# A change to a kernel

A Trainium2 kernel in raw Bass. Each change is traced through the code before it is run; then its result is given, and at the end why.

## The inputs

From the reference program:

~~~python
D_MODEL = 2048
BATCH = 1
SEQ = 256
DEPTH = 2
HEAD_DIM = 128
A_HEADS = 8
A_WIDTH = A_HEADS * HEAD_DIM
DILATED_BRANCHES = ((128, 1), (512, 4), (2048, 16))
A_QBLOCK = 128
B_WIDTH = D_MODEL - A_WIDTH
B_GROUP = 16
B_GROUPS = B_WIDTH // B_GROUP
B_STATE = 64
DT_MIN = 1e-3
DT_MAX = 1e-1
C_HEADS = D_MODEL // HEAD_DIM
C_WIDTH = C_HEADS * HEAD_DIM
GRID_W = 64
NA_ROWS_MAX = 8
NA_COLS = 16
T5_BUCKETS = 32
T5_MAX_DISTANCE = 1024
D_FF = 4 * D_MODEL
RMS_EPS = 1e-6
NEG_INF = -1e30
N_EVEN = (DEPTH + 1) // 2
N_ODD = DEPTH // 2
kernel_name = "hybrid_dilated_s5_neighbourhood_encoder"
_drawn_inputs = setup_inputs
def setup_inputs(seed: int = 0) -> dict:
    key = jax.random.key(seed)
    ks = jax.random.split(key, 22)
    f32 = jnp.float32
    nrm = lambda k, shape, sc: (jax.random.normal(k, shape, f32) * sc)
    lam_im_init = jnp.pi * jnp.arange(B_STATE, dtype=f32)
    return {
        "x": nrm(ks[0], (BATCH, SEQ, D_MODEL), 1.0),
        "t5_bias": nrm(ks[1], (T5_BUCKETS, A_HEADS), 0.5),
        "ab_w_in": nrm(ks[2], (N_EVEN, D_MODEL, 3 * A_WIDTH + B_WIDTH), D_MODEL ** -0.5),
        "ab_w_out": nrm(ks[3], (N_EVEN, A_WIDTH + B_WIDTH, D_MODEL), (A_WIDTH + B_WIDTH) ** -0.5),
        "s5_lam_re": -0.5 + nrm(ks[4], (N_EVEN, 2, B_GROUPS, B_STATE), 0.01),
        "s5_lam_im": lam_im_init + nrm(ks[5], (N_EVEN, 2, B_GROUPS, B_STATE), 0.01),
        "s5_log_step": jax.random.uniform(ks[6], (N_EVEN, 2, B_GROUPS), f32,
                                          minval=math.log(DT_MIN), maxval=math.log(DT_MAX)),
        "s5_b_re": nrm(ks[7], (N_EVEN, B_GROUPS, B_STATE, B_GROUP), (2 * B_GROUP) ** -0.5),
        "s5_b_im": nrm(ks[8], (N_EVEN, B_GROUPS, B_STATE, B_GROUP), (2 * B_GROUP) ** -0.5),
        "s5_c_re": nrm(ks[9], (N_EVEN, 2, B_GROUPS, B_GROUP, B_STATE), (2 * B_STATE) ** -0.5),
        "s5_c_im": nrm(ks[10], (N_EVEN, 2, B_GROUPS, B_GROUP, B_STATE), (2 * B_STATE) ** -0.5),
        "s5_d": nrm(ks[11], (N_EVEN, B_WIDTH), 1.0),
        "s5_w_glu": nrm(ks[12], (N_EVEN, B_WIDTH, B_WIDTH), B_WIDTH ** -0.5),
        "c_w_qkv": nrm(ks[13], (N_ODD, D_MODEL, 3 * C_WIDTH), D_MODEL ** -0.5),
        "c_w_out": nrm(ks[14], (N_ODD, C_WIDTH, D_MODEL), C_WIDTH ** -0.5),
        "c_rpb": nrm(ks[15], (N_ODD, C_HEADS, 2 * NA_ROWS_MAX - 1, 2 * NA_COLS - 1), 0.5),
        "norm_mix": 1.0 + nrm(ks[16], (DEPTH, D_MODEL), 0.02),
        "norm_mlp": 1.0 + nrm(ks[17], (DEPTH, D_MODEL), 0.02),
        "mlp_w1": nrm(ks[18], (DEPTH, D_MODEL, D_FF), D_MODEL ** -0.5),
        "mlp_w2": nrm(ks[19], (DEPTH, D_FF, D_MODEL), D_FF ** -0.5),
        "norm_final": 1.0 + nrm(ks[20], (D_MODEL,), 0.02),
    }
def setup_inputs(seed=0):
    import zlib
    import numpy as np
    out = dict(_drawn_inputs(seed))
    spreads = {}
    factors = {'s5_lam_re': 8.0,
     's5_b_re': 3.516,
     's5_b_im': 3.508,
     's5_c_re': 3.501,
     's5_c_im': 3.49,
     'norm_mix': 6.109,
     'norm_final': 2.842}
    for name, (base, spread) in spreads.items():
        noise = np.random.default_rng([zlib.crc32(name.encode()), seed]).standard_normal(out[name].shape)
        drawn = base * np.exp(spread * noise) if base else spread * noise
        out[name] = __import__('jax').numpy.asarray(drawn.astype(out[name].dtype))
    for name, factor in factors.items():
        out[name] = (out[name] * factor).astype(out[name].dtype)
    return out
~~~

## The kernel

This version passes the check below. Parts that the changes do not touch are left out, as marked.

~~~python
from contextlib import ExitStack
import numpy as np
import concourse.bass as bass
from concourse import mybir
F32 = mybir.dt.float32
F32R = mybir.dt.float32r
ALU = mybir.AluOpType
ACT = mybir.ActivationFunctionType
AX_X = mybir.AxisListType.X
P = 128
D = 2048
T = 256
KT = D // P
HD = 128
HA = 8
HC = 16
FF = 4 * D
QUARTER = FF // 4
CH = 16
NST = 64
# ... lines 21 to 23 left out
NT = NPAIR // PT
GRID_W = 64
ROWS = T // GRID_W
RPB_ROWS, RPB_COLS = 15, 31
RPB_PAD = 127
# ... lines 29 to 31 left out
BLK = 256
SUBK = 4
RAWK = 8
# ... lines 35 to 63 left out
SMALL_STEPS = 42
def at_head(o, h, part):
    return o[:, h, part, :] if isinstance(h, int) else o[:, bass.ds(h, 1), part, :].rearrange("p o t -> p (o t)")
def build(nc, ins, out):
    ctx = ExitStack()
    KB = 1024
    arena = (nc.sbuf_base + 31) // 32 * 32
    def at(name, shape, off, dt=F32):
        return nc.alloc_sbuf_tensor_at(name, shape, dt, offset=arena + int(off))
    with ctx:
        def sem(name):
            return ctx.enter_context(nc.semaphore(name))
# ... lines 76 to 81 stand in the diff
        ident = at("ident", [P, P], 116 * KB)
        ones = at("ones", [P, P], 116.5 * KB)
        gcol = at("gcol", [P, 88], 117 * KB)
# ... lines 85 to 90 stand in the diff
        v_a = at("v_a", [P, 2, HA * HD], U0 + 16 * KB)
        u = at("u", [P, NT, T], U0 + 24 * KB)
        bt = at("bt", [P, NT, 2, P], U0 + 32 * KB)
        fmat = at("fmat", [P, 2, 2, NPAIR, 2 * CH], U0 + 40 * KB)
# ... lines 95 to 104 left out
        neg_a = at("neg_a", [P, 2, T], U0 + 42 * KB)
        pt_a = at("pt_a", [P, 2, 2, 2, T], U0 + 44 * KB, F32R)
        qk_s = at("qk_s", [P, 3, 2, 2, T], U0 + 52 * KB, F32R)
# ... lines 108 to 117 stand in the diff
        ctmp = at("ctmp", [P, 2, 2, P], U0 + 74.25 * KB)
        rpbw = at("rpbw", [HC, 7, RPB_PAD], U0 + 76.75 * KB)
        nrm = at("nrm", [P, 4, T], U0 + 80.75 * KB)
# ... lines 121 to 123 left out
        hid = at("hid", [P, KT, 2, T], U0, F32R)
# ... lines 125 to 127 left out
        o_c = at("o_c", [P, HC, 2, T], U0 + 24 * KB, F32R)
# ... lines 129 to 132 left out
        xfin = at("xfin", [P, KT, T], U0)
        outs = at("outs", [P, 8, 512], U0 + 16 * KB)
        psum = ctx.enter_context(nc.psum_tensor("psum", [P, 8, 512], F32))
# ... lines 136 to 143 stand in the diff
        ones_set = sem("ones_set")
        rpb_zero, rpb_in, rpb_out = sem("rpb_zero"), sem("rpb_in"), sem("rpb_out")
        t5_out = sem("t5_out")
# ... lines 147 to 151 left out
        x_tr = sem("x_tr")
        x_ready = sem("x_ready")
        g_tr, g_ready = sem("g_tr"), sem("g_ready")
        t5_mm, t5_ev = sem("t5_mm"), sem("t5_ev")
        sq_done, ssum_done = sem("sq_done"), sem("ssum_done")
        norm_mm, norm_std, norm_rstd = sem("norm_mm"), sem("norm_std"), sem("norm_rstd")
        nrm_done = sem("nrm_done")
        act_hi, act_ready = sem("act_hi"), sem("act_ready")
        resid_sum = sem("resid_sum")
        relu_sum, relu_sq, hid_hi, hid_ready = sem("relu_sum"), sem("relu_sq"), sem("hid_hi"), sem("hid_ready")
        step_v = sem("step_v")
        step_a = sem("step_a")
        par_tr, par_ready = sem("par_tr"), sem("par_ready")
        b_tr, bt_ready = sem("b_tr"), sem("bt_ready")
# ... lines 166 to 206 left out
        def _(sp):
            def load_bias_c(h, b):
                for r in range(ROWS):
                    skew = bass.AP(tensor=rpb_dram.tensor, offset=(3 - r) * RPB_PAD + GRID_W - 1,
                                   ap=[[7 * RPB_PAD, HC], [HC * 7 * RPB_PAD - 1, GRID_W], [RPB_PAD, ROWS], [1, GRID_W]])
                    src = skew[bass.ds(h, 1)].rearrange("o p r c -> (o p) r c")
# ... lines 213 to 223 stand in the diff
                        sp.dma_start(raw[:, r % 4], src).then_inc(raw_in[r % 4], 16)
                    continue
                if j0 == J_QKV1:
                    sp.wait_ge(rpb_out, 16)
                if j0 == J_QKV1:
                    with sp.Fori(0, n // 6) as i:
                        for p in range(12):
                            block, piece = p // 2, p % 4
                            if p % 6 == 4:
                                sp.wait_ge(sc_sum, i * 4 + (HA + p // 6 * 2))
                                for b in range(2):
                                    load_bias_c(i * 4 + (p // 6 * 2 + b), b)
                            sp.wait_ge(lo_done, i * 24 + (4 * j0 + 2 * p - 6))
                            src = wk[:, RAWK * (p % 2):RAWK * (p % 2 + 1),
                                     bass.ds(i * (2 * BLK) + (block % 3 * D + block // 3 * BLK), BLK)]
                            sp.dma_start(raw[:, piece], src).then_inc(raw_in[piece], 16)
                    continue
                with sp.Fori(0, n // 2) as i:
                    for piece in range(4):
                        sp.wait_ge(lo_done, i * 8 + (4 * j0 + 2 * piece - 6))
                        if j0 == J_GLU:
                            src = wk[:, :, bass.ds(i * (4 * BLK) + piece * BLK, BLK)]
                        else:
                            src = wk[:, RAWK * (piece % 2):RAWK * (piece % 2 + 1),
                                     bass.ds(i * (2 * BLK) + piece // 2 * BLK, BLK)]
                        sp.dma_start(raw[:, piece], src).then_inc(raw_in[piece], 16)
            for g in range(8):
                sp.wait_ge(fin_ev, g + 1)
                sp.dma_start(out[0, (g % 2) * P:(g % 2 + 1) * P, (g // 2) * 512:(g // 2 + 1) * 512],
                             outs[:, g]).then_inc(out_done, 16)
            sp.wait_ge(out_done, 16 * 8)
        @block.gpsimd
        def _(pool):
            pchain = [0]
            def link(instruction):
                pchain[0] += 1
                instruction.then_inc(pool_step, 1)
                pool.wait_ge(pool_step, pchain[0])
            nc.gpsimd.memset(ones[:], 1.0).then_inc(ones_set, 1)
            nc.gpsimd.memset(eps_c, EPS).then_inc(ones_set, 1)
            nc.gpsimd.memset(bnat[:], 0.0).then_inc(b_zero, 1)
            nc.gpsimd.memset(rpbw[:], 0.0).then_inc(rpb_zero, 1)
            def norm_squares(n):
                for kt in range(KT):
                    pool.wait_ge(x_ready, X_BEFORE[n] + kt + 1)
# ... lines 269 to 285 stand in the diff
                return t[:, i].rearrange("p d g b -> p (d g) b")
            def angle_add(t, dst, a, b, n, into=None):
                ca, sa = rot(t, 0)[:, :, a:a + n], rot(t, 1)[:, :, a:a + n]
                cb = rot(t, 0)[:, :, b:b + 1].to_broadcast([P, 2 * NPAIR, n])
                sb_ = rot(t, 1)[:, :, b:b + 1].to_broadcast([P, 2 * NPAIR, n])
# ... lines 291 to 310 left out
            link(nc.gpsimd.tensor_tensor(c16, c16, tmp, ALU.subtract))
            link(nc.gpsimd.tensor_tensor(s16, s8, c8, ALU.mult))
            link(nc.gpsimd.tensor_tensor(s16, s16, s16, ALU.add))
            for n, count in ((1, 1), (2, 2), (4, 3)):
                angle_add(tab1, n + 1, 1, n, count)
            angle_add(tab1, None, 4, 4, 1, into=[par[:, 1 + k].rearrange("p d g -> p (d g)").unsqueeze(2) for k in range(2)])
            pool.wait_ge(rpb_out, 16)
            pool.wait_ge(f_ready, 4 * NT)
            HT = T // 2
            def table_low(m):
                if m >= 2 * NPAIR:
                    return
                pair, d = m // 2, m % 2
# ... lines 324 to 334 left out
                nc.gpsimd.tensor_tensor(co[:, 0:HT], co[:, 0:HT], so[:, HT:T], ALU.subtract).then_inc(tab_low, 1)
                nc.gpsimd.tensor_tensor(so[:, 0:HT], so[:, 0:HT], co[:, HT:T], ALU.add).then_inc(tab_low, 1)
            table_low(0)
            for m in range(2 * NPAIR):
# ... lines 339 to 341 left out
                nc.gpsimd.tensor_tensor(co[:, HT:T], co[:, HT:T], turned[:, 0], ALU.subtract).then_inc(tcs_done, 1)
                nc.gpsimd.tensor_tensor(so[:, HT:T], so[:, HT:T], turned[:, 1], ALU.add).then_inc(tcs_done, 1)
                pool.wait_ge(tcs_done, 2 * (m + 1))
                pool.wait_ge(bu_copied, m // 2 * 2 + 2)
                nc.gpsimd.tensor_tensor(pm[:, m % 4], pm[:, m % 4],
                                        co.unsqueeze(1).to_broadcast([P, 2, T]), ALU.mult).then_inc(pm_done, 1)
            pool.wait_ge(mask_in, 32)
            for h in range(HA):
                pool.wait_ge(bias_in[h % 2], 32 * (h // 2 + 1))
                nc.gpsimd.tensor_tensor(bias_a[:, h % 2], bias_a[:, h % 2], neg_a[:], ALU.add).then_inc(bias_masked, 1)
# ... lines 352 to 354 left out
            norm_low(2)
            pool.wait_ge(mask_in, 48)
            for h in range(HC):
                pool.wait_ge(bias_in[h % 2], 32 * HA // 2 + 64 * (h // 2 + 1))
                nc.gpsimd.tensor_tensor(bias_c[:, h % 2], bias_c[:, h % 2], neg_c[:], ALU.add).then_inc(bias_masked, 1)
            norm_squares(3)
            norm_low(3)
# ... lines 362 to 394 stand in the diff
                jp = (j0 + jb) % 2
                piece = 2 * jp + s // 2
                if s % 2 == 0:
                    a.wait_ge(raw_in[piece], raw_uses(i, j0, jb))
                if not (isinstance(i, int) and j0 + 2 * i + jb == 0):
                    a.wait_ge(subs_used, i * 8 + (4 * (j0 + jb) + s - 3))
                nc.scalar.activation(whl[:, s, :, 0, :], raw[:, piece, SUBK * (s % 2):SUBK * (s % 2 + 1), :],
                                     ACT.Copy).then_inc(hi_done, 1)
            def take_halves(i, j0, jb, glu_group=None):
# ... lines 404 to 407 left out
                for n in range(2):
                    if t + n >= 2:
                        a.wait_ge(tiles_out, i * 4 + (t + n - 1))
                    nc.scalar.activation(half[:, n], psum[:, banks + n, T:2 * T], ACT.Copy).then_inc(half_done, 1)
            def block_step(i, j0, jb, last=False):
                high(i, j0, jb, 3)
                if not last:
# ... lines 415 to 427 stand in the diff
                    block_step(i, j0, 0)
                    block_step(i, j0, 1)
# ... lines 430 to 450 stand in the diff
                                     ACT.Copy).then_inc(bt_ready, 1)
            for j in range(1, 4):
                block_step(0, j, 0)
            def take_bu(pair):
# ... lines 455 to 457 left out
                for m in (2 * pair, 2 * pair + 1):
                    if m >= 4:
                        a.wait_ge(y_mm, m - 3)
                    nc.scalar.activation(pm[:, m % 4].rearrange("p i t -> p (i t)"), psum[:, 4 + pair % 2, :],
                                         ACT.Copy).then_inc(bu_copied, 1)
            def table_turn(m):
# ... lines 464 to 471 left out
                for dst, src, by in ((tcs[:, m % 4, 0, T // 2:T], co, c128), (turned[:, 0], so, s128),
                                     (tcs[:, m % 4, 1, T // 2:T], so, c128), (turned[:, 1], co, s128)):
                    nc.scalar.activation(dst, src, ACT.Copy, scale=by).then_inc(tab_turned, 1)
            a.wait_ge(rpb_out, 16)
# ... lines 476 to 504 left out
            def exps(hh, b, ss, sums):
                a.wait_ge(sc_max, hh + 1)
                for qt in range(2):
                    extra = {"accum_out": stat[:, b, 1, qt:qt + 1]} if sums else {}
                    nc.scalar.activation(ss[:, b, qt], ss[:, b, qt], ACT.Exp,
                                         bias=stat[:, b, 0, qt:qt + 1], **extra).then_inc(exp_done, 1)
# ... lines 511 to 544 left out
            def glu_half(jb, g):
                take_halves(0, J_GLU + jb, 0, glu_group=g)
                for n in range(2):
                    f = 4 * jb + 2 * g + n
                    a.wait_ge(tiles_out, tile0(J_GLU + jb) + 2 * g + n + 1)
                    nc.scalar.activation(ysum[:, n], ysum[:, n], ACT.Tanh, scale=0.5).then_inc(glu_tanh, 1)
            high(0, J_GLU, 0, 3)
            for g in range(8):
                if g < 7:
                    high(0, J_GLU + 1 + g // 4, 0, g % 4)
                head_step(g)
                if g % 2:
                    glu_half(g // 4, g // 2 % 2)
            head_step(8)
            for f in range(NT):
# ... lines 560 to 569 stand in the diff
                    h = turn * 4 + (2 * pair + b)
                    out_high(h + HA, b, at_head(o_c, h, 0))
            def qkv_blocks(turn, first=False):
                t3 = turn * 3
                for jb in range(6):
                    pair, kind = jb // 3, jb % 3
                    high(t3, J_QKV1, jb, 3)
# ... lines 577 to 591 left out
            for s in range(3):
                high(0, J_OUT1, 1, s)
                if s == 0:
                    for b in range(2):
                        probs_high(HA + HC - 2 + b, b, pt_c)
                if s == 2:
                    outs_high_c(4, -1)
# ... lines 599 to 608 stand in the diff
        @block.vector
        def _(v):
            vchain = [0]
            def link(instruction):
                vchain[0] += 1
                instruction.then_inc(step_v, 1)
                v.wait_ge(step_v, vchain[0])
            def ts(dst, src, c0, c1, op0=ALU.mult, op1=ALU.add):
                return nc.vector.tensor_scalar(dst, src, c0, c1, op0, op1)
            def tt(dst, s0, s1, op):
                return nc.vector.tensor_tensor(dst, s0, s1, op)
            def stt(dst, s0, c, s1, op0, op1):
                return nc.vector.scalar_tensor_tensor(out=dst, in0=s0, scalar=c, in1=s1, op0=op0, op1=op1)
            R = [rows[:, k] for k in range(16)]
            v.wait_ge(rows_in, 16 * 5)
            link(nc.vector.tensor_scalar(R[0], R[0], -1e-4, None, ALU.min))
            v.wait_ge(step_a, 1)
            link(nc.vector.tensor_scalar(R[2], R[1], lstep, None, ALU.mult))
            link(ts(R[4], R[2], 1.0 / TWO_PI, MAGIC))
            link(nc.vector.tensor_scalar(R[4], R[4], MAGIC, None, ALU.subtract))
# ... lines 629 to 670 stand in the diff
                jp = (j0 + jb) % 2
                piece = 2 * jp + s // 2
                v.wait_ge(hi_done, i * 8 + (4 * (j0 + jb) + s + 1))
                tt(whl[:, s, :, 1, :], raw[:, piece, SUBK * (s % 2):SUBK * (s % 2 + 1), :],
                   whl[:, s, :, 0, :].bitcast(F32), ALU.subtract).then_inc(lo_done, 1)
            def tile_sum(i, j0, jb, n, dst, glu_group=None):
# ... lines 677 to 679 left out
                tt(dst, psum[:, banks + n, 0:T], half[:, n], ALU.add).then_inc(tiles_out, 1)
# ... lines 681 to 686 left out
            def residual(x0):
                def evac(i, j0, jb):
                    v.wait_ge(x_ready, i * 4 + (x0 + 2 * jb))
                    for n in range(2):
                        tile_sum(i, j0, jb, n, ysum[:, n])
                    for n in range(2):
                        v.wait_ge(tiles_out, i * 4 + (tile0(j0 + jb) + n + 1))
                        dst = x[:, bass.ds(i * 4 + (2 * jb + n), 1), :].rearrange("p o t -> p (o t)")
                        tt(dst, dst, ysum[:, n], ALU.add).then_inc(x_ready, 1)
                return evac
            def squared_relu(h0):
                def evac(i, j0, jb):
# ... lines 699 to 706 left out
                    for n in range(2):
                        v.wait_ge(tiles_out, i * 4 + (tile0(j0 + jb) + n + 1))
                        stt(hsq[:, n], ysum[:, n], 0.0, ysum[:, n], ALU.max, ALU.mult).then_inc(relu_sq, 1)
# ... lines 710 to 712 left out
                    for n in range(2):
                        v.wait_ge(hid_hi, at_[n])
                        tt(dst(n, 1), hsq[:, n], dst(n, 0).bitcast(F32), ALU.subtract).then_inc(hid_ready, 1)
                return evac
            def block_step(i, j0, jb, evac, last=False):
                low(i, j0, jb, 3)
                if not last:
                    for s in range(3):
                        low(i, j0, jb + 1, s)
                evac(i, j0, jb)
            def loop_blocks(j0, n, evac, first=False, last=False):
                if first:
                    block_step(0, j0, 0, evac)
                    block_step(0, j0, 1, evac)
                with v.Fori(1 if first else 0, n // 2 - (1 if last else 0)) as i:
                    block_step(i, j0, 0, evac)
                    block_step(i, j0, 1, evac)
                if last:
# ... lines 731 to 739 stand in the diff
                    else:
                        dst = nrm[:, kt % 4]
                        if kt >= 4:
                            v.wait_ge(act_ready, KT * n + kt - 3)
                    stt(dst, x[:, kt], gcol[:, gains + kt:gains + kt + 1], rstd[:], ALU.mult, ALU.mult) \
                        .then_inc(nrm_done, 1)
# ... lines 746 to 753 stand in the diff
            pv_ = psum[:, 4, :].rearrange("p (k r g) -> p k r g", k=4, g=2)
            zi_ = psum[:, 5, 0:P].rearrange("p (r g) -> p r g", g=2)
            for g in range(2):
                s_ = slice(NST * g, NST * (g + 1))
                nc.vector.tensor_copy(par[s_].rearrange("p k d r -> p k (d r)"), pv_[s_, 0:3, :, g]).then_inc(par_ready, 1)
            for g in range(2):
                s_ = slice(NST * g, NST * (g + 1))
                zr = pv_[s_, 3, :, g].rearrange("p (d r) -> p d r", d=2)
                zi = zi_[s_, :, g].rearrange("p (d r) -> p d r", d=2)
# ... lines 763 to 768 stand in the diff
            for c in range(2 * NT):
                d, t = c // NT, c % NT
                v.wait_ge(c_tr, c + 1)
                if c:
                    v.wait_ge(f_ready, 2 * c)
                src = psum[:, 4 + c % 2, 0:2 * P].rearrange("p (i r c) -> p i r c", i=2, c=CH)
                for k in range(2):
                    z = zt[:, d, k:k + 2, PT * t:PT * (t + 1), :].rearrange("p i r g -> p i (r g)")
                    tt(ctmp[:, k].rearrange("p i (r c) -> p i r c", c=CH), src,
                       z.unsqueeze(3).to_broadcast([P, 2, 2 * PT, CH]), ALU.mult).then_inc(c_mul, 1)
                for k in range(2):
                    v.wait_ge(c_mul, 2 * c + k + 1)
                    tt(fmat[:, d, k, PT * t:PT * (t + 1), :].rearrange("p r c -> p (r c)"),
                       ctmp[:, k, 0], ctmp[:, k, 1], ALU.add).then_inc(f_ready, 1)
            block_step(0, 3, 0, u_store)
            def terms(m):
                pair, d, sl = m // 2, m % 2, m % 4
                add, sub = (ALU.add, ALU.subtract) if d == 0 else (ALU.subtract, ALU.add)
                cosine, sine = [tcs[:, sl, k].unsqueeze(1).to_broadcast([P, 2, T]) for k in range(2)]
                return pair, d, sl, add, sub, cosine, sine
            def times_sine(m):
                pair, d, sl, add, sub, cosine, sine = terms(m)
                v.wait_ge(pm_done, m + 1)
                tt(p2[:, m % 2], psum[:, 4 + pair % 2].rearrange("p (i t) -> p i t", i=2)[:, ::-1], sine, ALU.mult).then_inc(sin_in, 1)
            def into_frame(m):
                pair, d, sl, add, sub, cosine, sine = terms(m)
                v.wait_ge(sin_in, m + 1)
                tt(pm[:, sl, 0], pm[:, sl, 0], p2[:, m % 2, 0], add).then_inc(frame_in, 1)
                tt(pm[:, sl, 1], pm[:, sl, 1], p2[:, m % 2, 1], sub).then_inc(frame_in, 1)
            def scan(m):
                pair, d, sl, add, sub, cosine, sine = terms(m)
# ... lines 800 to 805 left out
            def out_products(m):
                pair, d, sl, add, sub, cosine, sine = terms(m)
# ... lines 808 to 812 left out
            def out_of_frame(m):
                pair, d, sl, add, sub, cosine, sine = terms(m)
# ... lines 815 to 867 left out
            def probs(hh, b, ss, cnt):
                v.wait_ge(exp_done, hh * 2 + 2)
                if cnt is not None:
                    for qt in range(2):
                        nc.vector.scalar_tensor_tensor(out=ss[:, b, qt], in0=ss[:, b, qt], scalar=1.0,
                                                       in1=cnt[:, qt], op0=ALU.mult, op1=ALU.mult,
                                                       accum_out=stat[:, b, 1, qt:qt + 1]).then_inc(cnt_done, 1)
# ... lines 875 to 994 left out
            block_step(0, J_OUT1, 1, evac_out1)
            with v.Fori(1, 4) as i:
                block_step(i, J_OUT1, 0, evac_out1)
                block_step(i, J_OUT1, 1, evac_out1)
            norm(3, 48)
            mlp(J_MLP1, 112, 64, True)
# ... lines 1001 to 1021 stand in the diff
                t = tile0(j0 + jb)
                if t >= 4:
                    pe.wait_ge(tiles_out, i * 4 + (t - 2))
                for s in range(4):
                    pe.wait_ge(lo_done, i * 8 + (4 * (j0 + jb) + s + 1))
                    for k in range(SUBK):
# ... lines 1028 to 1030 left out
                        for n in range(2):
# ... lines 1032 to 1041 left out
                            last = pe.matmul(bank[:, 0:T], *little, start=False, stop=final, skip_group_check=True)
                    last.then_inc(subs_used, 1)
                    if between:
                        between(s)
            def by_count(semaphore, base, group=2):
                def ready(kt):
                    if kt % group == 0:
                        pe.wait_ge(semaphore, base + kt + group)
                return ready
            def nothing(kt):
                pass
            def loop_blocks(j0, n, operand, ready, token_major=False):
# ... lines 1054 to 1072 stand in the diff
                for k in range(4):
                    t, i = 2 * g + k // 2, k % 2
                    last = pe.transpose(psum[:, 6 + g % 2, k * P:(k + 1) * P],
# ... lines 1076 to 1082 stand in the diff
                d, t = c // NT, c % NT
                if c >= 2:
                    pe.wait_ge(c_mul, 2 * (c - 1))
                for i in range(2):
                    last = pe.transpose(psum[:, 4 + c % 2, i * P:(i + 1) * P],
                                        cnat[:, d, i, t].rearrange("p w s -> p (w s)"), ident[:])
                last.then_inc(c_tr, 1)
            block_mm(0, 3, 0, act, nothing)
            def s5_in(pair):
# ... lines 1092 to 1098 left out
                for i in range(2):
                    last = pe.matmul(psum[:, 4 + pair % 2, i * T:(i + 1) * T], bt[r, t, i, :], u[r, t, :],
                                     start=True, stop=True)
                last.then_inc(bu_done, 1)
            def s5_out(m):
# ... lines 1104 to 1110 left out
                for i in range(2):
                    last = pe.matmul(psum[r, 6 + t % 2, 0:T], fmat[:, d, i, pair, :], pm[:, m % 4, i],
# ... lines 1113 to 1126 left out
            def exact(dst, products):
                for c, (w, m) in enumerate(products):
                    for p, (wp, mp) in enumerate(((0, 0), (0, 1), (1, 0))):
                        last = pe.matmul(dst, w(wp), m(mp), start=(c == 0 and p == 0),
                                         stop=(c == len(products) - 1 and p == 2), skip_group_check=True)
                return last
            def scores(hh, b, q, k):
                if not (isinstance(hh, int) and hh < 2):
                    pe.wait_ge(sc_sum, hh - 1)
                for qt in range(2):
                    last = exact(psum[:, 4 + b, qt * T:(qt + 1) * T],
                                 [(lambda part: q(part)[:, qt * P:(qt + 1) * P], k)])
                last.then_inc(sc_mm, 1)
            def transposes(hh, b, ss):
# ... lines 1141 to 1143 left out
                for kt in range(2):
                    for qt in range(2):
                        last = pe.transpose(psum[:, 6 + b, kt * T + qt * P:kt * T + (qt + 1) * P],
# ... lines 1147 to 1161 left out
            for g in range(8):
# ... lines 1163 to 1167 left out
                for k in range(SUBK):
                    kt = SUBK * (s % 2) + k
                    pe.wait_ge(y_split, kt + 1)
                    for n in range(2):
# ... lines 1172 to 1175 left out
                        last = pe.matmul(bank[:, 0:T], whl[:, s, k, 1, cols], act[:, NT + kt, 0, :],
# ... lines 1177 to 1230 left out
            heads_ready = by_count(o_ready, HA, 2)
# ... lines 1232 to 1234 left out
                block_mm(i, J_OUT1, 0, o_c, nothing)
                block_mm(i, J_OUT1, 1, o_c, nothing)
            mlp(J_MLP1, 3, 64)
            norm(4)
            for g in range(8):
                q4, tt_ = g // 2, g % 2
                pe.wait_ge(nrm_done, 4 * KT + 4 * q4 + 4)
                if g >= 4:
                    pe.wait_ge(fin_ev, g - 3)
                for k in range(4):
                    last = pe.transpose(psum[:, g % 4, k * P:(k + 1) * P],
                                        xfin[:, 4 * q4 + k, tt_ * P:(tt_ + 1) * P], ident[:])
                last.then_inc(fin_tr, 1)
# ... lines 1248 to 1271 left out
def kernel(**inputs):
# ... lines 1273 to 1276 left out
    ins = {name: nc.dram_tensor(f"in_{name}", a.shape, F32, kind="ExternalInput").ap() for name, a in arrays.items()}
# ... lines 1278 to 1281 left out
~~~

## The check

Each version is built for the chip and then run in the instruction-level simulator with its race detector on. The run must end, and the outputs must be finite and agree with the reference within bounds. A version can fail by a data race, a semaphore race, a deadlock, NaN or inf, wrong values, a read of memory that it has not written, or a refusal by the build. The simulator fills memory that was never written with NaN and refuses most reads of bytes that still belong to an earlier tile.

## Change 1, to the kernel above

~~~diff
--- before.py
+++ after.py
@@ -76,6 +76,7 @@
         raw = at("raw", [P, 4, RAWK, BLK], 0)
         whl = at("whl", [P, 4, SUBK, 2, BLK], 32 * KB, F32R)
         x = at("x", [P, KT, T], 64 * KB)
+        xn = at("xn", [P, 2, D], 64 * KB)
         act = at("act", [P, KT, 2, T], 80 * KB, F32R)
         half = at("half", [P, 2, T], 112 * KB)
         ysum = at("ysum", [P, 2, T], 114 * KB)
@@ -85,6 +86,7 @@
         small = at("small", [P, 64], 117.5 * KB)
         eps_c = small[:, 0:1]
         lstep = small[:, 1:2]
+        tok = small[:, 2:6]
         stat = small[:, 8:32].rearrange("p (a k q) -> p a k q", a=2, k=6)
         U0 = 118 * KB
         qk_a = at("qk_a", [P, 2, HA, T], U0)
@@ -108,10 +110,10 @@
         v_s = at("v_s", [P, 3, 2, T], U0 + 64 * KB, F32R)
         cnat = at("cnat", [P, 2, 2, NT, 2, NST], U0)
         rows = at("rows", [P, 16, 2 * NST], U0 + 16 * KB)
-        t5sb = at("t5sb", [HA, 512], U0 + 24 * KB)
-        t5tab = at("t5tab", [32, HA], U0 + 26 * KB)
-        onehot = at("onehot", [32, 512], U0 + 27 * KB)
-        grow = at("grow", [88, P], U0 + 29 * KB)
+        t5sb = at("t5sb", [HA, 512], U0 + 32 * KB)
+        t5tab = at("t5tab", [32, HA], U0 + 34 * KB)
+        onehot = at("onehot", [32, 512], U0 + 35 * KB)
+        grow = at("grow", [88, P], U0 + 37 * KB)
         xin = at("xin", [P, 2, D], U0 + 40 * KB)
         bnat = at("bnat", [P, 2, NPAIR, 2 * CH], U0 + 56 * KB)
         zt = at("zt", [P, 2, 3, NPAIR, 2], U0 + 72.75 * KB)
@@ -136,8 +138,10 @@
         t5_dram = nc.dram_tensor("t5_rel", [P, HA, 512], F32).ap()
         rpb_dram = nc.dram_tensor("rpb_pad", [GRID_W, HC, 7 * RPB_PAD], F32).ap()
         raw_in = [sem(f"raw_in{s}") for s in range(4)]
-        x_in = sem("x_in")
-        small_in = sem("small_in")
+        x_in = [sem("x_in0"), sem("x_in1")]
+        ident_in, gain_in, t5_in = sem("ident_in"), sem("gain_in"), sem("t5_in")
+        tok_sq, tok_std, tok_inv, xn_done = sem("tok_sq"), sem("tok_std"), sem("tok_inv"), sem("xn_done")
+        xn_tr = sem("xn_tr")
         rows_in = sem("rows_in")
         b_in, c_in = sem("b_in"), sem("c_in")
         b_zero = sem("b_zero")
@@ -213,11 +217,13 @@
                     dst = bias_c[GRID_W * (r % 2):GRID_W * (r % 2 + 1), b, r // 2, :]
                     sp.dma_start(dst.rearrange("p (r c) -> p r c", r=ROWS), src).then_inc(bias_in[b], 16)
             for tt in range(2):
-                sp.dma_start(xin[:, tt, :], ins["x"][0, tt * P:(tt + 1) * P, :]).then_inc(x_in, 16)
+                sp.dma_start(xin[:, tt, :], ins["x"][0, tt * P:(tt + 1) * P, :]).then_inc(x_in[tt], 16)
             for j0, n, w in STREAM:
                 wk = w.rearrange("(k p) n -> p k n", p=P)
                 if j0 == 0:
                     for r in range(2 * n):
+                        if r == 1:
+                            sp.wait_ge(rows_in, 16 * 5)
                         if r >= 4:
                             sp.wait_ge(lo_done, 2 * r - 6)
                         src = wk[:, RAWK * (r % 2):RAWK * (r % 2 + 1), r // 2 * BLK:(r // 2 + 1) * BLK]
@@ -269,17 +275,15 @@
                     if kt == 0:
                         nc.gpsimd.tensor_tensor(ssum[:], x[:, 0], x[:, 0], ALU.mult).then_inc(ssum_done, 1)
                         continue
-                    pool.wait_ge(ssum_done, KT * n + kt)
+                    pool.wait_ge(ssum_done, KT * (n - 1) + kt)
                     nc.gpsimd.tensor_tensor(sq[:], x[:, kt], x[:, kt], ALU.mult).then_inc(sq_done, 1)
-                    pool.wait_ge(sq_done, (KT - 1) * n + kt)
+                    pool.wait_ge(sq_done, (KT - 1) * (n - 1) + kt)
                     nc.gpsimd.tensor_tensor(ssum[:], ssum[:], sq[:], ALU.add).then_inc(ssum_done, 1)
             def norm_low(n):
                 for kt in range(KT):
                     pool.wait_ge(act_hi, KT * n + kt + 1)
                     nc.gpsimd.tensor_tensor(act[:, kt, 1, :], nrm[:, kt % 4, :], act[:, kt, 0, :].bitcast(F32),
                                             ALU.subtract).then_inc(act_ready, 1)
-            norm_squares(0)
-            norm_low(0)
             pool.wait_ge(par_ready, 2)
             pool.wait_ge(bt_ready, 4)
             def rot(t, i):
@@ -362,33 +366,27 @@
             norm_squares(4)
         @block.scalar
         def _(a):
-            a.dma_start(ident[:], ins["c_ident"]).then_inc(small_in, 16)
-            a.dma_start(onehot[:], ins["c_onehot"]).then_inc(small_in, 16)
-            a.dma_start(t5tab[:], ins["t5_bias"]).then_inc(small_in, 16)
-            a.dma_start(grow[0:32, :], ins["norm_mix"].rearrange("l (k p) -> (l k) p", p=P)).then_inc(small_in, 16)
-            a.dma_start(grow[32:64, :], ins["norm_mlp"].rearrange("l (k p) -> (l k) p", p=P)).then_inc(small_in, 16)
-            a.dma_start(grow[64:80, :], ins["norm_final"].rearrange("(k p) -> k p", p=P)).then_inc(small_in, 16)
-            a.dma_start(grow[80:88, :], ins["s5_d"][0].rearrange("(k p) -> k p", p=P)).then_inc(small_in, 16)
+            a.dma_start(ident[:], ins["c_ident"]).then_inc(ident_in, 16)
+            a.dma_start(grow[0:32, :], ins["norm_mix"].rearrange("l (k p) -> (l k) p", p=P)).then_inc(gain_in, 16)
+            a.dma_start(grow[32:64, :], ins["norm_mlp"].rearrange("l (k p) -> (l k) p", p=P)).then_inc(gain_in, 16)
+            a.dma_start(grow[64:80, :], ins["norm_final"].rearrange("(k p) -> k p", p=P)).then_inc(gain_in, 16)
+            a.dma_start(grow[80:88, :], ins["s5_d"][0].rearrange("(k p) -> k p", p=P)).then_inc(gain_in, 16)
             for twice in range(2):
                 cols = slice(NST * twice, NST * (twice + 1))
                 a.dma_start(rows[:, 0, cols], ins["s5_lam_re"][0].rearrange("d g s -> (d g) s")).then_inc(rows_in, 16)
                 a.dma_start(rows[:, 1, cols], ins["s5_lam_im"][0].rearrange("d g s -> (d g) s")).then_inc(rows_in, 16)
             a.dma_start(lstep, ins["s5_log_step"].rearrange("a d (g o) -> (a d g) o", o=1)).then_inc(rows_in, 16)
-            a.wait_ge(b_zero, 1)
-            for i, name in enumerate(("s5_b_re", "s5_b_im")):
-                src = ins[name][0].rearrange("(r g) s c -> g s r c", g=2)
-                for g in range(2):
-                    a.dma_start(bnat[g * NST:(g + 1) * NST, i, :, g * CH:(g + 1) * CH], src[g]).then_inc(b_in, 16)
-            a.wait_ge(rpb_zero, 1)
-            a.dma_start(rpbw[:, :, 48:48 + RPB_COLS], ins["c_rpb"][0, :, 4:11, :]).then_inc(rpb_in, 16)
-            for d in range(2):
-                for i, name in enumerate(("s5_c_re", "s5_c_im")):
-                    src = ins[name][0, d].rearrange("(t g) c s -> (g c) t s", g=8)
-                    for twice in range(2):
-                        a.dma_start(cnat[:, d, i, :, twice, :], src).then_inc(c_in, 16)
-            a.wait_ge(rpb_in, 16)
-            a.dma_start(rpb_dram.rearrange("r h n -> h r n"), rpbw[:].rearrange("h r n -> h (r n)").unsqueeze(1)
-                        .to_broadcast([HC, GRID_W, 7 * RPB_PAD])).then_inc(rpb_out, 16)
+            a.wait_ge(ones_set, 2)
+            for tt in range(2):
+                a.wait_ge(x_in[tt], 16)
+                nc.scalar.activation(xn[:, tt], xin[:, tt], ACT.Square, accum_out=tok[:, tt:tt + 1]).then_inc(tok_sq, 1)
+            a.wait_ge(tok_sq, 2)
+            nc.scalar.activation(tok[:, 0:2], tok[:, 0:2], ACT.Sqrt, bias=eps_c, scale=1.0 / D).then_inc(tok_std, 1)
+            a.wait_ge(rows_in, 16 * 5)
+            nc.scalar.activation(lstep, lstep, ACT.Exp).then_inc(step_a, 1)
+            a.wait_ge(step_v, 1)
+            a.wait_ge(step_a, 1)
+            nc.scalar.activation(rows[:, 3], rows[:, 0], ACT.Exp, scale=lstep).then_inc(step_a, 1)
             def raw_uses(i, j0, jb):
                 return i * 16 + 16 * ((j0 + jb) // 2 + 1)
             def high(i, j0, jb, s):
@@ -415,13 +413,13 @@
                     for s in range(3):
                         high(i, j0, jb + 1, s)
                 take_halves(i, j0, jb)
-            def norm(n, base):
-                a.wait_ge(norm_mm, n + 1)
+            def norm(n):
+                a.wait_ge(norm_mm, n)
                 nc.scalar.activation(rstd[:], psum[:, 7, 0:T], ACT.Sqrt, bias=eps_c, scale=1.0 / D).then_inc(norm_std, 1)
                 if n == 4:
                     return
                 for kt in range(KT):
-                    a.wait_ge(nrm_done, KT * n + kt + 1)
+                    a.wait_ge(nrm_done, KT * (n - 1) + kt + 1)
                     nc.scalar.activation(act[:, kt, 0, :], nrm[:, kt % 4, :], ACT.Copy).then_inc(act_hi, 1)
             def loop_blocks(j0, n, first=False, last=False):
                 with a.Fori(1 if first else 0, n // 2 - (1 if last else 0)) as i:
@@ -430,21 +428,37 @@
                 if last:
                     block_step(n // 2 - 1, j0, 0)
                     block_step(n // 2 - 1, j0, 1, last=True)
-            a.wait_ge(rows_in, 16 * 5)
-            nc.scalar.activation(lstep, lstep, ACT.Exp).then_inc(step_a, 1)
-            a.wait_ge(step_v, 1)
-            a.wait_ge(step_a, 1)
-            nc.scalar.activation(rows[:, 3], rows[:, 0], ACT.Exp, scale=lstep).then_inc(step_a, 1)
+            for s in range(3):
+                high(0, 0, 0, s)
+            a.dma_start(onehot[:], ins["c_onehot"]).then_inc(t5_in, 16)
+            a.dma_start(t5tab[:], ins["t5_bias"]).then_inc(t5_in, 16)
+            a.wait_ge(b_zero, 1)
+            for i, name in enumerate(("s5_b_re", "s5_b_im")):
+                src = ins[name][0].rearrange("(r g) s c -> g s r c", g=2)
+                for g in range(2):
+                    a.dma_start(bnat[g * NST:(g + 1) * NST, i, :, g * CH:(g + 1) * CH], src[g]).then_inc(b_in, 16)
+            a.wait_ge(rpb_zero, 1)
+            a.dma_start(rpbw[:, :, 48:48 + RPB_COLS], ins["c_rpb"][0, :, 4:11, :]).then_inc(rpb_in, 16)
+            for d in range(2):
+                for i, name in enumerate(("s5_c_re", "s5_c_im")):
+                    src = ins[name][0, d].rearrange("(t g) c s -> (g c) t s", g=8)
+                    for twice in range(2):
+                        a.dma_start(cnat[:, d, i, :, twice, :], src).then_inc(c_in, 16)
+            a.wait_ge(rpb_in, 16)
+            a.dma_start(rpb_dram.rearrange("r h n -> h r n"), rpbw[:].rearrange("h r n -> h (r n)").unsqueeze(1)
+                        .to_broadcast([HC, GRID_W, 7 * RPB_PAD])).then_inc(rpb_out, 16)
+            for kt in range(KT):
+                a.wait_ge(xn_tr, kt // 2 + 1)
+                if kt == 0:
+                    a.wait_ge(g_ready, 1)
+                nc.scalar.activation(act[:, kt, 0, :], psum[:, 4 + kt // 2 % 4, kt % 2 * T:(kt % 2 + 1) * T], ACT.Copy,
+                                     scale=gcol[:, kt:kt + 1]).then_inc(act_hi, 1)
+            block_step(0, 0, 0)
             a.wait_ge(t5_mm, 1)
-            nc.scalar.activation(t5sb[:], psum[0:HA, 1, :], ACT.Copy).then_inc(t5_ev, 1)
+            nc.scalar.activation(t5sb[:], psum[0:HA, 7, :], ACT.Copy).then_inc(t5_ev, 1)
             a.wait_ge(t5_ev, 1)
             a.dma_start(t5_dram.rearrange("r h n -> h r n"),
                         t5sb[:].unsqueeze(1).to_broadcast([HA, P, 512])).then_inc(t5_out, 16)
-            for s in range(3):
-                high(0, 0, 0, s)
-            a.wait_ge(ones_set, 2)
-            norm(0, 0)
-            block_step(0, 0, 0)
             for g in range(4):
                 a.wait_ge(b_tr, g + 1)
                 nc.scalar.activation(bt[:, 2 * g:2 * g + 2].rearrange("p t i s -> p (t i s)"), psum[:, 6 + g % 2, :],
@@ -560,10 +574,10 @@
                 a.wait_ge(glu_out, f + 1)
                 nc.scalar.activation(act[:, NT + f, 0, :], u[:, f], ACT.Copy, scale=0.25).then_inc(ob_hi, 1)
             loop_blocks(J_OUT0, 8)
-            norm(1, 0)
+            norm(1)
             for k in range(8):
                 loop_blocks(J_MLP0 + 8 * k, 8)
-            norm(2, 0)
+            norm(2)
             a.dma_start(neg_c[:], ins["c_neg_c"]).then_inc(mask_in, 16)
             def outs_high_c(turn, pair):
                 for b in range(2):
@@ -599,10 +613,10 @@
             take_halves(0, J_OUT1, 0)
             block_step(0, J_OUT1, 1)
             loop_blocks(J_OUT1, 8, first=True)
-            norm(3, 0)
+            norm(3)
             for k in range(8):
                 loop_blocks(J_MLP1 + 8 * k, 8, last=(k == 7))
-            norm(4, 0)
+            norm(4)
             for g in range(8):
                 a.wait_ge(fin_tr, g + 1)
                 nc.scalar.activation(outs[:, g], psum[:, g % 4, :], ACT.Copy).then_inc(fin_ev, 1)
@@ -629,42 +643,12 @@
             link(stt(R[5], R[4], -C1, R[2], ALU.mult, ALU.add))
             link(stt(R[5], R[4], -C2, R[5], ALU.mult, ALU.add))
             link(stt(R[5], R[4], -C3, R[5], ALU.mult, ALU.add))
-            link(nc.vector.tensor_scalar(R[5], R[5], 0.25, None, ALU.mult))
-            link(tt(R[6], R[5], R[5], ALU.mult))
-            link(nc.vector.tensor_scalar(R[7], R[6], 1.0 / 362880, None, ALU.mult))
-            for c in (-1.0 / 5040, 1.0 / 120, -1.0 / 6):
-                link(stt(R[7], R[7], c, R[6], ALU.add, ALU.mult))
-            link(stt(R[7], R[7], 1.0, R[5], ALU.add, ALU.mult))
-            link(nc.vector.tensor_scalar(R[8], R[6], -1.0 / 3628800, None, ALU.mult))
-            for c in (1.0 / 40320, -1.0 / 720, 1.0 / 24, -0.5):
-                link(stt(R[8], R[8], c, R[6], ALU.add, ALU.mult))
-            link(nc.vector.tensor_scalar(R[8], R[8], 1.0, None, ALU.add))
-            for s_, c_, s2, c2 in ((7, 8, 11, 8), (11, 8, 13, 14)):
-                link(stt(R[s2], R[s_], 2.0, R[c_], ALU.mult, ALU.mult))
-                link(stt(R[12], R[s_], -2.0, R[s_], ALU.mult, ALU.mult))
-                link(nc.vector.tensor_scalar(R[c2], R[12], 1.0, None, ALU.add))
-            v.wait_ge(step_a, 2)
-            link(tt(R[9], R[3], R[14], ALU.mult))
-            link(nc.vector.tensor_scalar(R[9], R[9], 1.0, None, ALU.subtract))
-            link(tt(R[10], R[3], R[13], ALU.mult))
-            link(tt(R[12], R[0], R[0], ALU.mult))
-            link(tt(R[11], R[1], R[1], ALU.mult))
-            link(tt(R[12], R[12], R[11], ALU.add))
-            link(nc.vector.reciprocal(R[12], R[12]))
-            link(tt(R[5], R[9], R[0], ALU.mult))
-            link(tt(R[6], R[10], R[1], ALU.mult))
-            link(tt(R[5], R[5], R[6], ALU.add))
-            link(tt(R[5], R[5], R[12], ALU.mult))
-            link(tt(R[6], R[10], R[0], ALU.mult))
-            link(tt(R[7], R[9], R[1], ALU.mult))
-            link(tt(R[6], R[6], R[7], ALU.subtract))
-            link(tt(R[6], R[6], R[12], ALU.mult))
-            link(nc.vector.memset(zt[:], 0.0))
-            assert vchain[0] == SMALL_STEPS, vchain[0]
-            for g in range(KT // 2):
-                v.wait_ge(x_tr, g + 1)
-                nc.vector.tensor_copy(x[:, 2 * g:2 * g + 2].rearrange("p k t -> p (k t)"),
-                                      psum[:, 4 + g % 4, :]).then_inc(x_ready, 2)
+            v.wait_ge(tok_std, 1)
+            nc.vector.reciprocal(tok[:, 2:4], tok[:, 0:2]).then_inc(tok_inv, 1)
+            v.wait_ge(tok_inv, 1)
+            for tt_ in range(2):
+                nc.vector.tensor_scalar(xn[:, tt_], xin[:, tt_], tok[:, 2 + tt_:3 + tt_], None, ALU.mult) \
+                    .then_inc(xn_done, 1)
             v.wait_ge(g_tr, 1)
             nc.vector.tensor_copy(gcol[:], psum[:, 0, 0:88]).then_inc(g_ready, 1)
             def low(i, j0, jb, s):
@@ -731,9 +715,9 @@
                     block_step(n // 2 - 1, j0, 0, evac)
                     block_step(n // 2 - 1, j0, 1, evac, last=True)
             def norm(n, gains):
-                v.wait_ge(norm_std, n + 1)
+                v.wait_ge(norm_std, n)
                 nc.vector.reciprocal(rstd[:], rstd[:]).then_inc(norm_rstd, 1)
-                v.wait_ge(norm_rstd, n + 1)
+                v.wait_ge(norm_rstd, n)
                 for kt in range(KT):
                     if n == 4:
                         dst = xfin[:, kt]
@@ -746,8 +730,42 @@
             for s in range(3):
                 low(0, 0, 0, s)
             v.wait_ge(g_ready, 1)
-            norm(0, 0)
-            v.wait_ge(t5_out, 16)
+            for kt in range(KT):
+                v.wait_ge(act_hi, kt + 1)
+                stt(act[:, kt, 1, :], psum[:, 4 + kt // 2 % 4, kt % 2 * T:(kt % 2 + 1) * T], gcol[:, kt:kt + 1],
+                    act[:, kt, 0, :].bitcast(F32), ALU.mult, ALU.subtract).then_inc(act_ready, 1)
+            link(nc.vector.tensor_scalar(R[5], R[5], 0.25, None, ALU.mult))
+            link(tt(R[6], R[5], R[5], ALU.mult))
+            link(nc.vector.tensor_scalar(R[7], R[6], 1.0 / 362880, None, ALU.mult))
+            for c in (-1.0 / 5040, 1.0 / 120, -1.0 / 6):
+                link(stt(R[7], R[7], c, R[6], ALU.add, ALU.mult))
+            link(stt(R[7], R[7], 1.0, R[5], ALU.add, ALU.mult))
+            link(nc.vector.tensor_scalar(R[8], R[6], -1.0 / 3628800, None, ALU.mult))
+            for c in (1.0 / 40320, -1.0 / 720, 1.0 / 24, -0.5):
+                link(stt(R[8], R[8], c, R[6], ALU.add, ALU.mult))
+            link(nc.vector.tensor_scalar(R[8], R[8], 1.0, None, ALU.add))
+            for s_, c_, s2, c2 in ((7, 8, 11, 8), (11, 8, 13, 14)):
+                link(stt(R[s2], R[s_], 2.0, R[c_], ALU.mult, ALU.mult))
+                link(stt(R[12], R[s_], -2.0, R[s_], ALU.mult, ALU.mult))
+                link(nc.vector.tensor_scalar(R[c2], R[12], 1.0, None, ALU.add))
+            v.wait_ge(step_a, 2)
+            link(tt(R[9], R[3], R[14], ALU.mult))
+            link(nc.vector.tensor_scalar(R[9], R[9], 1.0, None, ALU.subtract))
+            link(tt(R[10], R[3], R[13], ALU.mult))
+            link(tt(R[12], R[0], R[0], ALU.mult))
+            link(tt(R[11], R[1], R[1], ALU.mult))
+            link(tt(R[12], R[12], R[11], ALU.add))
+            link(nc.vector.reciprocal(R[12], R[12]))
+            link(tt(R[5], R[9], R[0], ALU.mult))
+            link(tt(R[6], R[10], R[1], ALU.mult))
+            link(tt(R[5], R[5], R[6], ALU.add))
+            link(tt(R[5], R[5], R[12], ALU.mult))
+            link(tt(R[6], R[10], R[0], ALU.mult))
+            link(tt(R[7], R[9], R[1], ALU.mult))
+            link(tt(R[6], R[6], R[7], ALU.subtract))
+            link(tt(R[6], R[6], R[12], ALU.mult))
+            link(nc.vector.memset(zt[:], 0.0))
+            assert vchain[0] == SMALL_STEPS, vchain[0]
             u_store = store(lambda i, j0, jb, n: u[:, 2 * (j0 + jb - J_U) + n])
             block_step(0, 0, 0, u_store)
             v.wait_ge(par_tr, 1)
@@ -763,6 +781,10 @@
                 for k, src, sign in ((0, zr, 1.0), (1, zi, -1.0), (2, zr, -1.0)):
                     nc.vector.tensor_scalar(zt[s_, :, k, :, g], src, sign, None, ALU.mult).then_inc(par_ready, 1)
             block_step(0, 1, 0, u_store)
+            for g in range(KT // 2):
+                v.wait_ge(x_tr, g + 1)
+                nc.vector.tensor_copy(x[:, 2 * g:2 * g + 2].rearrange("p k t -> p (k t)"),
+                                      psum[:, 4 + g % 4, :]).then_inc(x_ready, 2)
             block_step(0, 2, 0, u_store)
             v.wait_ge(par_ready, 8)
             v.wait_ge(x_tr, 8)
@@ -1001,21 +1023,23 @@
             norm(4, 64)
         @block.tensor
         def _(pe):
-            pe.wait_ge(small_in, 16 * 7)
+            pe.wait_ge(ident_in, 16)
+            pe.wait_ge(gain_in, 16 * 4)
             pe.transpose(psum[:, 0, 0:88], grow[:, :], ident[0:88, 0:88]).then_inc(g_tr, 1)
-            pe.matmul(psum[0:HA, 1, :], t5tab[:], onehot[:], start=True, stop=True).then_inc(t5_mm, 1)
-            pe.wait_ge(x_in, 32)
-            for g in range(KT // 2):
-                if g >= 4:
-                    pe.wait_ge(x_ready, 2 * (g - 3))
+            def transpose_x(src, g):
                 for k in range(2):
                     for tt_ in range(2):
                         kt = 2 * g + k
                         last = pe.transpose(psum[:, 4 + g % 4, k * T + tt_ * P:k * T + (tt_ + 1) * P],
-                                            xin[:, tt_, kt * P:(kt + 1) * P], ident[:])
-                last.then_inc(x_tr, 1)
+                                            src[:, tt_, kt * P:(kt + 1) * P], ident[:])
+                return last
+            pe.wait_ge(xn_done, 2)
+            for g in range(KT // 2):
+                if g >= 4:
+                    pe.wait_ge(act_ready, 2 * (g - 3))
+                transpose_x(xn, g).then_inc(xn_tr, 1)
             def norm(n):
-                pe.wait_ge(ssum_done, KT * (n + 1))
+                pe.wait_ge(ssum_done, KT * n)
                 pe.matmul(psum[:, 7, 0:T], ones[:], ssum[:], start=True, stop=True).then_inc(norm_mm, 1)
             def block_mm(i, j0, jb, operand, ready, token_major=False, between=None):
                 banks = 2 * ((j0 + jb) % 2)
@@ -1054,19 +1078,17 @@
                 with pe.Fori(0, n // 2) as i:
                     block_mm(i, j0, 0, operand, ready, token_major)
                     block_mm(i, j0, 1, operand, ready, token_major)
-            pe.wait_ge(ones_set, 1)
-            pe.wait_ge(x_ready, 16)
-            norm(0)
             pe.wait_ge(g_ready, 1)
-            pe.wait_ge(t5_ev, 1)
             block_mm(0, 0, 0, act, by_count(act_ready, 0))
+            pe.wait_ge(t5_in, 32)
+            pe.matmul(psum[:HA, 7, :], t5tab[:], onehot[:], start=True, stop=True).then_inc(t5_mm, 1)
             pe.wait_ge(step_v, SMALL_STEPS)
             pe.wait_ge(step_a, 2)
             for k, src in enumerate((3, 14, 13, 5, 6)):
                 last = pe.transpose(psum[:, 4 + k // 4, (k % 4) * P:(k % 4 + 1) * P], rows[:, src], ident[:])
             last.then_inc(par_tr, 1)
             pe.wait_ge(b_in, 16 * 4)
-            pe.wait_ge(norm_std, 1)
+            pe.wait_ge(t5_ev, 1)
             for g in range(4):
                 if g >= 2:
                     pe.wait_ge(bt_ready, g - 1)
@@ -1076,7 +1098,16 @@
                                         bnat[:, i, PT * t:PT * (t + 1), :].rearrange("p r c -> p (r c)"), ident[:])
                 last.then_inc(b_tr, 1)
             block_mm(0, 1, 0, act, nothing)
+            for g in range(KT // 2):
+                if g >= 4:
+                    pe.wait_ge(x_ready, 2 * (g - 3))
+                elif g >= 2:
+                    pe.wait_ge(bt_ready, 4)
+                else:
+                    pe.wait_ge(par_ready, 8)
+                transpose_x(xin, g).then_inc(x_tr, 1)
             block_mm(0, 2, 0, act, nothing)
+            pe.wait_ge(x_ready, KT)
             pe.wait_ge(c_in, 16 * 8)
             pe.wait_ge(par_ready, 8)
             for c in range(2 * NT):
~~~

### Trace

1. Hunks in order.
- `xn` is added at 64 KB, over `x`. `tok` is `small[:, 2:6]`.
- `t5sb`, `t5tab`, `onehot`, `grow` move from U0+24.. to U0+32..37 KB.
- Semaphores: `x_in` and `small_in` are split; `tok_*`, `xn_done`, `xn_tr` are new.
- SP: per-tile `x_in`, and a `rows_in` wait before weight load 1.
- Pool: `norm_squares(0)` and `norm_low(0)` go, and counts shift to n-1.
- ACT: DMAs are reordered. Token sums of squares and `Sqrt` are added. The first `act` high half is read from PSUM banks 4-7. The t5 evacuation is from bank 7.
- ACT `norm`: waits shift to n-1 and the `base` argument goes.
- DVE: token scaling into `xn`, and the low half from PSUM. The row chain moves later, `norm(0, 0)` and `v.wait_ge(t5_out, 16)` go, and the copies into `x` move after block 1.
- PE: `xn` transposes, later `xin` transposes, t5 matmul into bank 7, and changed guards.

2. Token statistics. Does everything get written before it is read? ACT waits `ones_set` 2 and `x_in[tt]` 16, writes squares to `xn` and sums to `tok[:, 0:2]`, then waits `tok_sq` 2 before the in-place `Sqrt`. DVE waits `tok_std` 1, takes the reciprocal into columns 2:4, waits `tok_inv`, and overwrites `xn`. Its reads of `xin` follow the DMAs through ACT. `tok` takes columns 2-5, clear of `eps_c` (0), `lstep` (1) and `stat` (8 up). Closed by those waits.

3. Start-up cycles. SP waits `rows_in` 80, and ACT queues those five DMAs with no wait ahead of them. ACT waits `step_v` 1, which DVE's first link gives after `rows_in`. DVE then needs `step_a` 1, which ACT issues before that wait. DVE's `tok_std` wait is met by ACT code ahead of `high`. PE's `xn_done` 2 follows. No cycle here.

4. `xn` over `x`. DVE writes `x` after `x_tr`, which PE gives after the `xin` transposes. DVE has also passed `act_hi` 16, and ACT needed `xn_tr` 8 for that, so all reads of `xn` are done. Closed.

5. The first normalised operand, banks 4-7. PE fills bank `4 + g % 4` with kt = 2g and 2g+1, then increments `xn_tr`.
- ACT at kt=0 waits `xn_tr` 1, reads bank 4 columns 0:256 and increments `act_hi` to 1. At kt=1 the wait is again `xn_tr` 1, already met, so ACT goes straight on to bank 4 columns 256:512.
- DVE at kt=0 waits `act_hi` 1, then reads bank 4 columns 0:256 with `stt`. Nothing orders DVE's kt=0 read against ACT's kt=1 read. Both start as soon as ACT's kt=0 read ends, in one bank, on all 128 partitions.
- A middle trip, kt=6 and 7, is the same in bank 7. So is the last pair, kt=14 and 15, in bank 7 again.

6. Is read against read harmless? The Trainium skill's PSUM page says that two different engines on one bank and quadrant at once collide, ScalarE read with VectorE read included, and that disjoint columns do not help. The colliding reads return wrong data. `act_hi` orders only ACT's kt before DVE's kt; no wait makes ACT's kt+1 follow DVE's kt. The kernel's own S5 path differs: there Pool's product waits `bu_copied` for both copies of the pair before `pm_done` lets DVE into the bank. Here an odd kt has no such barrier. This is a bank conflict on the ordinary schedule.

7. Refill of those banks. PE at g=4 waits `act_ready` 2, so DVE has finished kt 0 and 1, and through `act_hi` ACT has too. At g=7 it waits `act_ready` 8. The refill is ordered. The t5 matmul into bank 7 comes after `block_mm(0, 0, 0, ...)`, whose `by_count(act_ready, 0)` waits reach 16. Closed.

8. The moved t5 buffers. `bt` is 8*2*128*4 = 8 KB at U0+32..40 KB, so `t5sb` (U0+32..34) is exactly `bt[:, 0:2]` on partitions 0-7. ACT evacuates bank 7 into `t5sb`, waits `t5_ev`, and starts the DMA from `t5sb` to `t5_dram` with `t5_out`. Next comes `a.wait_ge(b_tr, 1)` and the write of `bt[:, 0:2]`. PE gives `b_tr` after `b_in` 64 and `t5_ev` 1, neither of which says that the DMA has read its source.

9. Does another wait cover it? The old `v.wait_ge(t5_out, 16)` protected `u`, and it was removed. No printed line between the DMA and the `bt` write waits for `t5_out`. The DMA expands eight rows 128 times, 2 MB written to DRAM, against a few transposes on PE. The Trainium skill's DMA page gives the completion semaphore as the ordering available to a kernel author. ACT's write therefore races with the DMA's read, a second unordered pair. `onehot`, `t5tab` and `grow` were read by PE before `b_tr`, so they are safe.

10. Later banks. The `xin` transposes at g=0,1 (banks 4, 5) wait `par_ready` 8 = 2 + 6; g=2,3 (banks 6, 7) wait `bt_ready` 4; g=4.. wait `x_ready`. The C transposes wait `x_ready` 16. Ordered.

11. Shifted counts. With `norm(0)` gone, `nrm_done` gets 16 increments in each of norms 1 to 4, 64 in all. `act_hi` and `act_ready` keep KT*n, since the new path supplies their first 16. The final PE loop is untouched: `pe.wait_ge(nrm_done, 4 * KT + 4 * q4 + 4)` asks for 68 at g=0. The printed increments stop at 64, so PE would stall there, then ACT on `fin_tr` and SP on `fin_ev`. This fault is certain but sits at the very end.

12. Weighing. Three faults stand: the shared-bank reads of step 5, the `t5sb`/`bt` overlap of step 8, and the stale final count of step 11. The first two are unordered on every schedule and are met in the opening phase; the stall comes only after the last layer. The forecast is a data race first, with the deadlock as the alternative if neither early pair is reported.

Verdict before the run: it fails with a data race (chance of passing: 2 in 100).

### Result

The version failed with a data race.

~~~text
PsumBankConflict: PSUM bank conflict (core 0): DVE READ(psum) and the earlier Activation READ(psum) both use PSUM bank 4, partitions 0-31, and nothing orders them: the earlier instruction is Activation instruction #36 and engine DVE is only synchronized with Activation instructions through #35.
Prior Instruction I-2692 : ACT Activation wait:S[xn_tr]>=1 out=[dt.float32r@act_53_set+512:[[8192, 128], [1, 256]]] in=[dt.float32@psum_set+2304:[[4096, 128], [1, 256]], 0, dt.float32@gcol_58_set+1:[[88, 128], [1, 1]], 0] func=ActivationFunctionType.Copy  update:S[act_hi]++1
Current Instruction I-5633 : DVE TensorScalarPtr wait:S[act_hi]>=1 out=[dt.float32r@act_53_set+256:[[8192, 128], [1, 256]]] in=[dt.float32@psum_set+2048:[[4096, 128], [1, 256]], dt.float32@gcol_58_set:[[88, 128], [1, 1]], dt.float32@act_53_set:[[8192, 128], [1, 256]]] op0=AluOpType.mult reverse0=False op1=AluOpType.subtract reverse1=False apply_transpose=False is_tensor_scalar_addr=False is_scalar_tensor_tensor=True is_tensor_tensor_scan=False negate_second_output=False  update:S[act_ready]++1
~~~

## Trying a fix

Steps 5 and 6 found this: Activation instruction #36 is ACT's kt=1 read of bank 4, and DVE's kt=0 `stt`, after `act_hi` 1, is synchronized only through #35. DVE must wait for both copies of a pair. Steps 9 and 11 need `t5_out` awaited and `3 * KT`.

~~~diff
--- before.py
+++ after.py
@@ -460,4 +460,5 @@
             a.dma_start(t5_dram.rearrange("r h n -> h r n"),
                         t5sb[:].unsqueeze(1).to_broadcast([HA, P, 512])).then_inc(t5_out, 16)
+            a.wait_ge(t5_out, 16)
             for g in range(4):
                 a.wait_ge(b_tr, g + 1)
@@ -732,5 +733,5 @@
             v.wait_ge(g_ready, 1)
             for kt in range(KT):
-                v.wait_ge(act_hi, kt + 1)
+                v.wait_ge(act_hi, kt // 2 * 2 + 2)
                 stt(act[:, kt, 1, :], psum[:, 4 + kt // 2 % 4, kt % 2 * T:(kt % 2 + 1) * T], gcol[:, kt:kt + 1],
                     act[:, kt, 0, :].bitcast(F32), ALU.mult, ALU.subtract).then_inc(act_ready, 1)
@@ -1270,5 +1271,5 @@
             for g in range(8):
                 q4, tt_ = g // 2, g % 2
-                pe.wait_ge(nrm_done, 4 * KT + 4 * q4 + 4)
+                pe.wait_ge(nrm_done, 3 * KT + 4 * q4 + 4)
                 if g >= 4:
                     pe.wait_ge(fin_ev, g - 3)
~~~

DVE now enters a bank only after both ACT reads of the pair; ACT's next pair lies in another bank, and PE refills only after `act_ready`. ACT gives both `act_hi` increments of a pair without waiting for DVE's `stt` of that pair, so no cycle arises. The `t5_out` wait depends only on a DMA already issued. The last norm counts `nrm_done` from 48 to 64, which the final waits now match. The remaining risk is a buffer overlap or count in left-out lines, so passing is likely. Chance of passing: 85 in 100.

The patched version passed the check.

The pass confirms that the three edits together satisfy the check (the patched version was not run on a chip). The new `act_hi` wait cures the bank conflict; it gives up the overlap of DVE's even trip with ACT's odd one. ACT also stands still until the `t5_out` DMA ends before it writes `bt`; placing `t5sb` clear of `bt` is another mend. No run tested the last two edits alone.

## Why change 1 failed

The deciding rule comes from the message and from the Trainium skill's PSUM page: two engines may not be in one bank and quadrant together, reads against reads and disjoint columns included. Before the change, DVE alone copied banks 4-7 into `x` at start-up, and ACT took its high halves from `nrm` in SBUF, so no such pair existed. The page reports an error status and mostly wrong data for colliding readers, so a chip would be harmed where the reads overlap (not run).

The trace in hindsight. The forecast was right. Step 5 decided it and step 6 supplied the rule. Step 7's `by_count` argument rests partly on left-out lines, since the call of `ready` is not printed.

The failing run stopped at the bank conflict, so it settles neither the `t5sb`/`bt` overlap of steps 8 and 9 nor the stall of step 11. The patched version mends both in the same patch, so neither was seen to fail by itself. Its last loop asks for `3 * KT + 4 * q4 + 4`, which is 52 at g=0 and 64 at g=7, within the 64 increments.

To carry over. When a change has two engines access the same PSUM bank and quadrant in per-slice trips, check that a wait orders every access of one against every access of the other, whichever goes first, since neither disjoint columns nor both being reads makes an overlap safe.
